# Transformer layers with windowed attention, state-space scan, expert lookup and gated attention

A Trainium2 kernel in raw Bass, and a series of changes to it. Each change is traced through the code, then its result is given.

The kernel runs a chain of stages (normalisation, projection, attention, state-space scan, expert lookup), each a block in which the engines run their own loops and meet only at semaphores. In `attention`, the tensor engine computes the scores of unit `i` into bank `i % 2`, transposes the exponentials into bank `2 + i % 2` and accumulates the product with the values in bank `4 + o`. The vector engine adds the bias and takes the minimum (`low`), applies `twice` where it is given (`count`), copies the transposed weights to `pt` (`put`) and divides by the sum (`out`); the scalar engine computes the exponential. The buffers `sb_`, `pr`, `pc` and `pt` have two slots, chosen by `i % 2`. The counts of `scored`, `least`, `expd`, `counted`, `turned`, `placed` and `mixed`, with `sunk` for the sinks, order the handovers, and the tensor and vector engines' loops are staggered over the units.

## The inputs

The reference program's inputs, by name, type and shape:

~~~text
x: float32 [1, 256, 1024]
meta_tokens: float32 [16, 1024]
norm1_g: float32 [1, 1024]
w_in: float32 [1, 1024, 1280]
q_norm_g: float32 [1, 64]
k_norm_g: float32 [1, 64]
attn_sinks: float32 [1, 8]
ssm_a_re: float32 [1, 32, 64]
ssm_a_im: float32 [1, 32, 64]
ssm_log_dt: float32 [1, 32]
ssm_b_re: float32 [1, 32, 64, 16]
ssm_b_im: float32 [1, 32, 64, 16]
ssm_c_re: float32 [1, 32, 16, 64]
ssm_c_im: float32 [1, 32, 16, 64]
ssm_d: float32 [1, 512]
ssm_glu_w: float32 [1, 512, 512]
ssm_glu_b: float32 [1, 512]
attn_out_g: float32 [1, 512]
ssm_out_g: float32 [1, 512]
w_out: float32 [1, 1024, 1024]
norm2_g: float32 [1, 1024]
peer_w_query: float32 [1, 1024, 2048]
peer_sub_keys: float32 [1, 8, 2, 128, 128]
peer_u: float32 [1, 16384, 1024]
peer_v: float32 [1, 16384, 1024]
ln_e_2: float32 [1, 1024]
w_in_e_2: float32 [1, 1024, 4096]
qkn_e_2: float32 [1, 4, 64]
lam_e_2: float32 [1, 4, 64]
subln_e_2: float32 [1, 128]
w_out_e_2: float32 [1, 1024, 1024]
ln_o_2: float32 [1, 1024]
w_in_o_2: float32 [1, 1024, 3864]
qkn_o_2: float32 [1, 6, 64]
phi_pe_2: float32 [1, 2, 32, 64]
phi_w1_2: float32 [1, 2, 2048, 128]
phi_w2_2: float32 [1, 2, 128, 64]
w_out_o_2: float32 [1, 1024, 1024]
~~~

## The kernel

This version passes the check below. Parts that the changes do not touch are left out, as marked.

~~~python
from contextlib import ExitStack
import numpy as np
import concourse.bass as bass
from concourse import mybir
ALU = mybir.AluOpType
ACT = mybir.ActivationFunctionType
AX = mybir.AxisListType
F32 = mybir.dt.float32
U32 = mybir.dt.uint32
P = 128
D = 1024
KT = D // P
SEQ = 256
QT = SEQ // P
META = 16
TOK = META + SEQ
DH = 64
W_HEADS = 8
EPS = 1e-6
MASKED = 1e30
LAM_INIT = 0.8 - 0.6
CHUNK = 512
RING = 4
SG = 32
SC = 16
SN = 64
ST = SG * SN // P
PH = 8
NKEY = 128
TOPK = 16
EXPERTS = NKEY * NKEY
TWO_PI = 2.0 * np.pi
TWO_PI_HI = 6.28125
TWO_PI_LO = TWO_PI - TWO_PI_HI
ROUND = 12582912.0
COLS = {}
_n = 0
for _name, _w in (("norm1", KT), ("mix", KT), ("ln_e", KT), ("ln_o", KT), ("norm2", KT), ("qn", 1), ("kn", 1),
                  ("qkn_e", 4), ("qkn_o", 6), ("lr", ST), ("li", ST), ("logdt", ST), ("ssm_d", 4),
                  ("cmp_row", 1), ("halfpi", 1)):
    COLS[_name] = (_n, _n + _w)
    _n += _w
NCOLS = _n
ROWS = {}
# ... lines 45 to 49 left out
NROWS = _n
CHUNKS = []
# ... lines 52 to 55 left out
FIRST = {}
for _i, (_m, _c, _) in enumerate(CHUNKS):
    FIRST.setdefault(_m, _i)
class Weights:
    def __init__(self, nc, ctx, dram):
        self.ring = ctx.enter_context(nc.sbuf_tensor("w_ring", [P, RING, KT, CHUNK], F32))
        self.loaded = [ctx.enter_context(nc.semaphore(f"w_loaded{i}")) for i in range(RING)]
        self.used = ctx.enter_context(nc.semaphore("w_used"))
# ... lines 64 to 75 left out
    def wait(self, pe, i):
        pe.wait_ge(self.loaded[i % RING], 16 * (i // RING + 1))
    def at(self, i, k, a, b):
        return self.ring[:, i % RING, k, a:b]
class Signal:
    def __init__(self, sem):
        self.sem, self.base, self.added = sem, 0, 0
    def add(self, n=1):
        self.added += n
        return self.sem, n
    def at(self, n):
        return self.sem, self.base + n
# ... lines 88 to 100 left out
def bc(ap, n):
    return ap.unsqueeze(2).to_broadcast([ap.shape[0], ap.shape[1], n])
def bm(ap, n):
    return ap.unsqueeze(1).to_broadcast([ap.shape[0], n, ap.shape[1]])
# ... lines 105 to 108 left out
class Stage:
# ... lines 110 to 113 left out
    def sb(self, name, shape, dt=F32):
        return self.ctx.enter_context(self.nc.sbuf_tensor(f"{self.name}_{name}", shape, dt))
    def sem(self, name):
        if name not in self.core.signals:
            self.core.signals[name] = Signal(self.core.enter_context(self.nc.semaphore(name)))
# ... lines 119 to 127 left out
def norm_transpose(nc, core, name, t, src, gain, groups, weights, freed, meta=None, first=None):
    G = max(groups, 1)
    w = D // G
    parts = [(src[:, q, :], P, META + q * P, q) for q in range(QT)]
    if meta is not None:
        parts.append((meta, META, 0, QT))
    NP = len(parts)
    with Stage(nc, name, core) as s:
# ... lines 136 to 138 left out
        rstd = s.sb("rstd", [P, NP * G])
        xn = s.sb("xn", [P, NP, D]) if groups else None
        summed, mean, root, normed, turned, placed, vchain, achain = (
            s.sem(x) for x in ("summed", "mean", "root", "normed", "turned", "placed", "vchain", "achain"))
        with nc.Block(no_gpsimd_drain=True) as block:
            @block.sync
            def _(sp):
                weights.load_until(sp, freed)
            @block.scalar
            def _(act):
                if groups:
                    ch = Chain(act, achain)
                    for a, rows, _, i in parts:
                        if first is not None:
                            act.wait_ge(first[i], 16)
                        for g in range(G):
                            ch.step(act.activation(sq[0:rows, 0:w], a[:, g * w:(g + 1) * w], ACT.Square,
                                                   accum_out=ss[0:rows, i * G + g:i * G + g + 1]))
                        act.sem_inc(*summed.add())
                        act.wait_ge(*mean.at(i + 1))
                        act.activation(rt[0:rows, i * G:(i + 1) * G], ss[0:rows, i * G:(i + 1) * G],
                                       ACT.Sqrt).then_inc(*root.add())
            @block.vector
            def _(dve):
                ch = Chain(dve, vchain)
                def place(n):
                    a, rows, c0, i = parts[n]
                    for h in range(2):
                        dve.wait_ge(*turned.at(2 * n + h + 1))
                        b = (2 * n + h) % 4
                        o = t.XT[:, 4 * h:4 * h + 4, c0:c0 + rows]
                        ps = t.PS[b][:, :].rearrange("p (k m) -> p k m", k=4)[:, :, 0:rows]
                        if gain is None:
                            dve.tensor_copy(o, ps).then_inc(*placed.add())
                        else:
                            dve.tensor_tensor(o, ps, bc(t.col(gain)[:, 4 * h:4 * h + 4], rows),
                                              ALU.mult).then_inc(*placed.add())
# ... lines 176 to 191 left out
            def _(pe):
                for n, (a, rows, _, i) in enumerate(parts):
                    if groups:
                        pe.wait_ge(*normed.at(G * (n + 1)))
                    for h in range(2):
                        u = 2 * n + h
                        if u >= 4:
                            pe.wait_ge(*placed.at(u - 3))
                        for k in range(4):
                            x = xn[0:rows, i, :] if groups else a
                            c = (4 * h + k) * P
                            ins = pe.transpose(t.PS[u % 4][:, k * P:k * P + rows], x[:, c:c + P],
                                               t.ident[0:rows, 0:rows])
                        ins.then_inc(*turned.add())
class HeadNorms:
    def __init__(self, s, groups):
# ... lines 208 to 228 left out
    def vector(self, dve, first, end):
        if self.chain is None:
            self.chain = Chain(dve, self.steps)
        ch = self.chain
# ... lines 233 to 244 left out
def project(nc, core, name, t, jobs, weights, freed, loads=(), ahead=None, norms=(), spans=None):
    with Stage(nc, name, core) as s:
        summed, out_v, out_a, landed = (s.sem(x) for x in ("summed", "out_v", "out_a", "landed"))
        ahead_v, ahead_a = ahead(s) if ahead is not None else (None, None)
        heads = HeadNorms(s, norms) if norms else None
        spans = spans or {}
        on_v = [j[4] == "add" or i % 2 == 0 for i, j in enumerate(jobs)]
        def copied(eng, i):
            if on_v[i]:
                eng.wait_ge(*out_v.at(sum(on_v[:i + 1])))
            else:
                eng.wait_ge(*out_a.at(i + 1 - sum(on_v[:i + 1])))
        with nc.Block(no_gpsimd_drain=True) as block:
            @block.sync
            def _(sp):
                for dst, src in loads:
                    sp.dma_start(dst, src).then_inc(*landed.add(16))
                weights.load_until(sp, freed)
                if loads:
                    sp.wait_ge(*landed.at(16 * len(loads)))
            @block.tensor
            def _(pe):
                for i, (pairs, rows, width, _, _, chunk, last) in enumerate(jobs):
                    if chunk is not None:
                        weights.wait(pe, chunk)
                    if i >= 6:
                        copied(pe, i - 6)
                    n = len(pairs)
                    for k, (a, b) in enumerate(pairs):
                        ins = pe.matmul(t.PS[i % 6][0:rows, 0:width], a, b, start=k == 0, stop=k == n - 1)
                    ins.then_inc(*summed.add())
                    if last:
                        pe.wait_ge(*summed.at(i + 1))
                        pe.sem_inc(weights.used, 1)
            @block.vector
            def _(dve):
                if ahead_v is not None:
                    ahead_v(dve)
                for i, (_, rows, width, dst, kind, _, _) in enumerate(jobs):
                    if on_v[i]:
                        dve.wait_ge(*summed.at(i + 1))
                        ps = t.PS[i % 6][0:rows, 0:width]
                        if kind == "add":
                            dve.tensor_tensor(dst, ps, dst, ALU.add).then_inc(*out_v.add())
                        else:
                            dve.tensor_copy(dst, ps).then_inc(*out_v.add())
                    if i in spans:
                        heads.vector(dve, *spans[i])
            @block.scalar
            def _(act):
                if ahead_a is not None:
                    ahead_a(act)
                for i, (_, rows, width, dst, kind, _, _) in enumerate(jobs):
                    if not on_v[i]:
                        act.wait_ge(*summed.at(i + 1))
                        act.activation(dst, t.PS[i % 6][0:rows, 0:width], ACT.Copy).then_inc(*out_a.add())
                    if i in spans:
                        heads.scalar(act, *spans[i], copied)
# ... lines 303 to 311 left out
def head_norm(nc, core, name, t, parts, weights, freed, ready=()):
    with Stage(nc, name, core) as s:
# ... lines 314 to 319 left out
        xn = s.sb("xn", [P, total, DH])
        squared, mean, root, normed, turned, placed, vchain = (
            s.sem(x) for x in ("squared", "mean", "root", "normed", "turned", "placed", "vchain"))
        offs = np.cumsum([0] + [a.shape[1] for a, _ in parts])
        turns = [(n, *x) for n, (_, tt) in enumerate(parts) for x in tt]
        todo = [n for n in range(len(parts)) if n not in ready]
        def normal(n):
            return parts[n][0] if n in ready else xn[0:parts[n][0].shape[0], offs[n]:offs[n + 1], :]
        doubled = s.sb("doubled", [P, max(1, sum(1 for x in turns if isinstance(x[1], tuple))), 2, DH])
        with nc.Block(no_gpsimd_drain=True) as block:
            @block.sync
            def _(sp):
                weights.load_until(sp, freed)
            @block.scalar
            def _(act):
                for i in range(len(todo) + 1):
                    if i < len(todo):
                        a = parts[todo[i]][0]
                        if i >= 2:
                            act.wait_ge(*mean.at(i - 1))
                        act.activation(sq[0:a.shape[0], i % 2, 0:a.shape[1], :], a,
                                       ACT.Square).then_inc(*squared.add())
                    if i and todo:
                        n = todo[i - 1]
                        rows, sl = parts[n][0].shape[0], slice(offs[n], offs[n + 1])
                        act.wait_ge(*mean.at(i))
                        act.activation(rt[0:rows, sl], ss[0:rows, sl], ACT.Sqrt).then_inc(*root.add())
            @block.vector
            def _(dve):
                ch = Chain(dve, vchain)
                count = {"doubled": 0, "turned": 0}
                def sums(n):
                    if n in ready:
# ... lines 353 to 359 left out
                def scale(n):
                    a, tt = parts[n]
                    rows, sl = a.shape[0], slice(offs[n], offs[n + 1])
                    if n not in ready:
                        dve.wait_ge(*root.at(todo.index(n) + 1))
                        ch.step(dve.reciprocal(rstd[0:rows, sl], rt[0:rows, sl]))
# ... lines 366 to 368 left out
                            ch.step(dve.tensor_copy(doubled[0:rows, count["doubled"]],
                                                    normal(n)[:, heads[0]:heads[0] + 1, :]
                                                    .to_broadcast([rows, 2, DH])))
                            count["doubled"] += 1
                    dve.sem_inc(*normed.add())
                def place(n):
                    rows = parts[n][0].shape[0]
                    for heads, gain, scaled, dst in parts[n][1]:
                        i = count["turned"]
                        dve.wait_ge(*turned.at(i + 1))
                        dve.tensor_scalar(dst, t.PS[i % 6][:, 0:rows], gain, -0.125 if scaled else 1.0, ALU.mult,
                                          ALU.mult).then_inc(*placed.add())
                        count["turned"] += 1
                for i in range(len(parts) + 2):
                    if i < len(parts):
                        sums(i)
                    if 1 <= i <= len(parts):
                        scale(i - 1)
                    if i >= 2:
                        place(i - 2)
            @block.tensor
            def _(pe):
                nd = 0
                for i, (n, heads, _, _, _) in enumerate(turns):
                    rows = parts[n][0].shape[0]
                    pe.wait_ge(*normed.at(n + 1))
                    if i >= 6:
                        pe.wait_ge(*placed.at(i - 5))
                    if isinstance(heads, tuple):
                        x = doubled[0:rows, nd].rearrange("p a d -> p (a d)")
                        nd += 1
                    else:
                        x = normal(n)[:, heads:heads + 2, :].rearrange("p a d -> p (a d)")
                    pe.transpose(t.PS[i % 6][:, 0:rows], x, t.ident[0:rows, 0:rows]).then_inc(*turned.add())
def attention(nc, core, name, t, units, outs, weights, freed, bias, sinks=None, twice=None):
    NU = len(units)
    with Stage(nc, name, core) as s:
        WM = max(sum(k.shape[1] for k, _ in u[1]) for u in units)
        sb_ = s.sb("s", [P, 2, WM])
        pr = s.sb("p", [P, 2, WM])
        pc = s.sb("pc", [P, 2, WM]) if twice is not None else pr
        mn = s.sb("mn", [P, NU])
        den = s.sb("den", [P, NU])
        dsk = s.sb("dsk", [P, NU])
        rden = s.sb("rden", [P, NU])
        pt = s.sb("pt", [P, 2, 3, P])
        scored, least, expd, sunk, counted, turned, placed, mixed, written, vch = (
            s.sem(x) for x in ("scored", "least", "expd", "sunk", "counted", "turned", "placed", "mixed",
                               "written", "vch"))
        last = {}
        first_u = {}
        for i, u in enumerate(units):
            last[u[3]] = i
            first_u.setdefault(u[3], i)
        order = sorted(last)
        assert len(order) <= 4
        with nc.Block(no_gpsimd_drain=True) as block:
            @block.sync
            def _(sp):
                weights.load_until(sp, freed)
            @block.tensor
            def _(pe):
                def scores(i):
                    q, keys = units[i][0], units[i][1]
                    if i >= 2:
                        pe.wait_ge(*least.at(i - 1))
                    c = 0
                    for n, (k, _) in enumerate(keys):
                        w = k.shape[1]
                        ins = pe.matmul(t.PS[i % 2][:, c:c + w], q, k, start=True, stop=True)
                        c += w
                    ins.then_inc(*scored.add())
                def turn(i):
                    pe.wait_ge(*(counted if twice is not None else expd).at(i + 1))
                    if i >= 2:
                        pe.wait_ge(*placed.at(i - 1))
                    c = 0
                    for n, (k, _) in enumerate(units[i][1]):
                        w = k.shape[1]
                        ins = pe.transpose(t.PS[2 + i % 2][0:w, n * P:(n + 1) * P], pc[:, i % 2, c:c + w],
                                           t.ident[:, :])
                        c += w
                    ins.then_inc(*turned.add())
                def mix(i):
                    _, keys, _, o, (c0, c1) = units[i]
                    pe.wait_ge(*placed.at(i + 1))
                    for n, (k, v) in enumerate(keys):
                        w = k.shape[1]
                        ins = pe.matmul(t.PS[4 + o][:, c0:c1], pt[0:w, i % 2, n, :], v, start=n == 0,
                                        stop=n == len(keys) - 1)
                    ins.then_inc(*mixed.add())
                for i in range(NU + 2):
                    if i < NU:
                        scores(i)
                    if 1 <= i <= NU:
                        turn(i - 1)
                    if i >= 2:
                        mix(i - 2)
            @block.vector
            def _(dve):
                ch = Chain(dve, vch)
                def low(i):
                    _, keys, bcols, _, _ = units[i]
                    w = sum(k.shape[1] for k, _ in keys)
                    dve.wait_ge(*scored.at(i + 1))
                    if i >= 2:
                        dve.wait_ge(*expd.at(i - 1))
                    start = float(3e38) if sinks is None else sinks(i)
                    dve.tensor_tensor_reduce(sb_[:, i % 2, 0:w], t.PS[i % 2][:, 0:w], bias(i), 1.0, start,
                                             ALU.add, ALU.min, mn[:, i:i + 1]).then_inc(*least.add())
                def count(i):
                    w = sum(k.shape[1] for k, _ in units[i][1])
                    dve.wait_ge(*expd.at(i + 1))
                    if i >= 2:
                        dve.wait_ge(*turned.at(i - 1))
                    dve.tensor_tensor_reduce(pc[:, i % 2, 0:w], pr[:, i % 2, 0:w], twice(i), 1.0, 0.0,
                                             ALU.mult, ALU.add, den[:, i:i + 1]).then_inc(*counted.add())
                def put(i):
                    keys = units[i][1]
                    dve.wait_ge(*turned.at(i + 1))
                    if i >= 2:
                        dve.wait_ge(*mixed.at(i - 1))
                    full = [n for n, (k, _) in enumerate(keys) if k.shape[1] == P]
                    part = [n for n, (k, _) in enumerate(keys) if k.shape[1] < P]
                    ops = []
                    if full:
                        ops.append((pt[:, i % 2, 0:len(full), :],
                                    t.PS[2 + i % 2][:, 0:len(full) * P].rearrange("p (n m) -> p n m", m=P)))
                    for n in part:
                        w = keys[n][0].shape[1]
                        ops.append((pt[0:w, i % 2, n, :], t.PS[2 + i % 2][0:w, n * P:(n + 1) * P]))
                    for a, b in ops[:-1]:
                        ch.step(dve.tensor_copy(a, b))
                    dve.tensor_copy(*ops[-1]).then_inc(*placed.add())
                def out(o):
                    dst, rows = outs[o]
                    a, b = first_u[o], last[o] + 1
                    dve.wait_ge(*expd.at(b))
                    if sinks is not None:
                        dve.wait_ge(*sunk.at(b))
                        ch.step(dve.tensor_tensor(den[:, a:b], den[:, a:b], dsk[:, a:b], ALU.add))
                    if twice is not None:
                        dve.wait_ge(*counted.at(b))
                    ch.step(dve.reciprocal(rden[:, a:b], den[:, a:b]))
                    if rows is not None:
                        ch.step(dve.tensor_scalar(rden[:, a:b], rden[:, a:b], rows, None, ALU.mult))
                    dve.wait_ge(*mixed.at(b))
                    w = dst.shape[2]
                    ps = t.PS[4 + o][:, 0:(b - a) * w].rearrange("p (h d) -> p h d", d=w)
                    dve.tensor_tensor(dst, ps, bc(rden[:, a:b], w), ALU.mult).then_inc(*written.add())
                for i in range(NU + 2):
                    if i < NU:
                        low(i)
                    if twice is not None and 1 <= i <= NU:
                        count(i - 1)
                    if 1 <= i <= NU:
                        put(i - 1)
                    for o in order:
                        if i == last[o] + 2:
                            out(o)
            @block.scalar
            def _(act):
                for i in range(NU):
                    w = sum(k.shape[1] for k, _ in units[i][1])
                    act.wait_ge(*least.at(i + 1))
                    if i >= 2:
                        act.wait_ge(*(counted if twice is not None else turned).at(i - 1))
                    kw = {} if twice is not None else {"accum_out": den[:, i:i + 1]}
                    act.activation(pr[:, i % 2, 0:w], sb_[:, i % 2, 0:w], ACT.Exp, bias=mn[:, i:i + 1],
                                   scale=-1.0, **kw).then_inc(*expd.add())
                    if sinks is not None:
                        act.activation(dsk[:, i:i + 1], sinks(i), ACT.Exp, bias=mn[:, i:i + 1],
                                       scale=-1.0).then_inc(*sunk.add())
class SsmTables:
    def __init__(self, s, t, late):
        self.t, self.late = t, late
        self.COS, self.SIN = s.sb("cos", [P, ST, TOK]), s.sb("sin", [P, ST, TOK])
        sm = s.sb("small", [P, 14, ST])
        (self.dt, self.th, self.mag, self.cth, self.sth, self.nr, self.ni, self.den, self.cfr, self.cfi, self.u1,
         self.u2, self.frac, self.kk) = (sm[:, i, :] for i in range(14))
    def work(self, s):
        t = self.t
        lr, li, COS, SIN = t.col("lr"), t.col("li"), self.COS, self.SIN
        wv = SIN
        dt_, th, mag, nr, ni, den, u1, u2, frac, kk = (self.dt, self.th, self.mag, self.nr, self.ni, self.den,
                                                       self.u1, self.u2, self.frac, self.kk)
        dts, turns_out, sines, tch = (s.sem(x) for x in ("dts", "turns_out", "sines", "tch"))
        def vector(dve):
            ch = Chain(dve, tch)
            dve.wait_ge(*dts.at(1))
            ch.step(dve.tensor_tensor(th, li, dt_, ALU.mult))
            dve.tensor_tensor(u1, lr, dt_, ALU.mult).then_inc(*turns_out.add())
            ch.step(dve.tensor_scalar(kk, th, 1.0 / TWO_PI, ROUND, ALU.mult, ALU.add))
            ch.step(dve.tensor_scalar(kk, kk, ROUND, None, ALU.subtract))
            ch.step(dve.scalar_tensor_tensor(frac, kk, -TWO_PI_HI, th, ALU.mult, ALU.add))
            ch.step(dve.scalar_tensor_tensor(frac, kk, -TWO_PI_LO, frac, ALU.mult, ALU.add))
            ch.step(dve.tensor_scalar(frac, frac, 1.0 / TWO_PI, None, ALU.mult))
            dve.wait_ge(self.late, 16 * 2)
            ch.step(dve.tensor_tensor(wv[:, :, :], bc(frac, TOK), bm(t.row("time"), ST), ALU.mult))
            ch.step(dve.tensor_scalar(COS[:, :, :], wv[:, :, :], ROUND, ROUND, ALU.add, ALU.subtract))
            ch.step(dve.tensor_tensor(wv[:, :, :], wv[:, :, :], COS[:, :, :], ALU.subtract))
            dve.scalar_tensor_tensor(COS[:, :, :], wv[:, :, :], -1.0, wv[:, :, :], ALU.mult,
                                     ALU.max).then_inc(*turns_out.add())
            dve.wait_ge(*sines.at(2))
            dve.wait_ge(*dts.at(2))
# ... lines 574 to 585 left out
        def scalar(act):
            act.activation(dt_, t.col("logdt"), ACT.Exp).then_inc(*dts.add())
            act.wait_ge(*turns_out.at(1))
            act.activation(mag, u1, ACT.Exp).then_inc(*dts.add())
            act.wait_ge(*turns_out.at(2))
            act.activation(SIN[:, :, :], wv[:, :, :], ACT.Sin, scale=6.283185).then_inc(*sines.add())
            act.activation(COS[:, :, :], COS[:, :, :], ACT.Sin, bias=t.col("halfpi"),
                           scale=-6.283185).then_inc(*sines.add())
        return vector, scalar
def ssm(nc, core, t, tb, weights, freed):
    with Stage(nc, "ssm", core) as s:
# ... lines 597 to 615 left out
        with nc.Block(no_gpsimd_drain=True) as block:
            @block.sync
            def _(sp):
                for a, b in ((br, "b_re"), (bi, "b_im"), (cr, "c_re"), (ci, "c_im")):
                    sp.dma_start(a[:, :, :], t.dram[b]).then_inc(*loaded.add(16))
                sp.dma_start(glu_w[:, :, :], t.dram["glu_w"].rearrange("(k p) n -> p k n", p=P)
                             ).then_inc(*loaded.add(16))
                weights.load_until(sp, freed)
            @block.scalar
            def _(act):
                for q in range(QT):
                    act.wait_ge(*summed.at(ST + 1))
                    act.activation(z[:, q, :], t.PS[4 + q][:, :], ACT.Gelu).then_inc(*geld.add())
                for q in range(QT):
                    act.wait_ge(*biased.at(q + 1))
                    act.activation(gl[:, q, :], gl[:, q, :], ACT.Sigmoid).then_inc(*sigd.add())
            @block.vector
            def _(dve):
# ... lines 634 to 649 left out
                def rotate(j):
# ... lines 651 to 654 left out
                    PR, PI = t.PS[2 * b][:, 0:TOK], t.PS[2 * b + 1][:, 0:TOK]
# ... lines 656 to 690 left out
            def _(pool):
                def turn(j):
                    b = j % 2
                    pool.wait_ge(*scanned.at(2 * j + 2))
                    if j >= 2:
                        pool.wait_ge(*summed.at(j))
                    pool.tensor_tensor(g4[:, b, 2, :], SIN[:, j, META:], r2[:, b, 0, META:], ALU.mult)
                    pool.tensor_tensor(g4[:, b, 3, :], COS[:, j, META:], r2[:, b, 1, META:],
                                       ALU.mult).then_inc(*turned_p.add())
                for j in range(ST + 1):
                    if j < ST:
                        b = j % 2
                        pool.wait_ge(*rotated.at(4 * j + 4))
                        if j >= 2:
                            pool.wait_ge(*scanned.at(2 * j - 2))
                        pool.tensor_tensor(v2[:, b, 0, :], m4[:, b, 0, :], m4[:, b, 1, :], ALU.add)
                        pool.tensor_tensor(v2[:, b, 1, :], m4[:, b, 2, :], m4[:, b, 3, :],
                                           ALU.subtract).then_inc(*added.add())
                    if j:
                        turn(j - 1)
            @block.tensor
            def _(pe):
# ... lines 713 to 727 left out
                def out(j):
                    b = j % 2
                    pe.wait_ge(*turned_v.at(2 * j + 2))
                    pe.wait_ge(*turned_p.at(j + 1))
                    if j == 0:
                        pe.wait_ge(*coefs.at(2))
                    for q in range(QT):
                        for x, c in ((0, cpr), (1, cnr), (2, cni), (3, cni)):
                            ins = pe.matmul(t.PS[4 + q][:, 2 * SC * j:2 * SC * (j + 1)],
                                            g4[:, b, x, q * P:(q + 1) * P], c[:, j, :], start=False,
                                            stop=x == 3, skip_group_check=True)
                    ins.then_inc(*summed.add())
# ... lines 740 to 755 left out
def peer(nc, core, t, S, weights, freed, loads, ahead):
    NI = QT * PH
    RU, RV, RD = 7, 7, 3
    PER = CHUNK // (2 * P)
    with Stage(nc, "peer", core) as s:
# ... lines 761 to 783 left out
        A = s.sb("A", [P, NI, TOPK])
# ... lines 785 to 787 left out
        def vslot(n):
            i = n % RV
            return vr[:, i, :] if i < RV - QT else t.mixed[:, i - (RV - QT), :]
        vch, chosen, expd, dotted, geld, acted, diagd, spent, total = (
            s.sem(x) for x in ("vch", "chosen", "expd", "dotted", "geld", "acted", "diagd", "spent", "total"))
        ul = [s.sem(f"u_loaded{i}") for i in range(RU)]
        vl = [s.sem(f"v_loaded{i}") for i in range(RV)]
        with nc.Block(no_gpsimd_drain=True) as block:
            @block.sync
            def _(sp):
                sp.dma_start(keys[:, :, :], t.dram["keys"]).then_inc(*keys_in.add(16))
                weights.load_until(sp, freed)
                for dst, src in loads:
                    sp.dma_start(dst, src).then_inc(*landed.add(16))
                sp.wait_ge(*landed.at(16 * len(loads)))
            @block.vector
            def _(dve):
# ... lines 805 to 816 left out
                def best_pairs(it):
                    ch.mark(dve.tensor_copy(fi[:, :, :], iu[:, :, :]))
                    ch.step(dve.tensor_tensor(cand[:, :, :], bc(v[:, 0, :], TOPK), bm(v[:, 1, :], TOPK), ALU.add))
                    if it >= 2:
                        dve.wait_ge(*expd.at(it - 1))
                    scs = sc[:, it % 2, :]
                    top16(scs, cu[:, :], cand[:, :, :].rearrange("p a b -> p (a b)"), TOPK * TOPK)
# ... lines 824 to 842 left out
                def dot(it):
                    q = it // PH
                    for k in range(TOPK):
# ... lines 846 to 849 left out
                        if k % 4 == 2 and it + 2 < NI:
                            choice[k // 4](it + 2)
                    dve.wait_ge(*expd.at(it + 1))
                    ch.step(dve.reciprocal(rden[:, it:it + 1], den[:, it:it + 1]))
                    dve.wait_ge(*geld.at(it + 1))
# ... lines 855 to 870 left out
            def _(act):
                def weigh(it):
                    act.wait_ge(*chosen.at(it + 1))
                    act.activation(ex[:, it, :], sc[:, it % 2, :], ACT.Exp, bias=nm[:, it:it + 1],
                                   accum_out=den[:, it:it + 1]).then_inc(*expd.add())
                def copy_scores(h):
                    for side in range(2):
# ... lines 878 to 973 left out
def even_gates(nc, core, t, pj, o3, weights, freed):
    with Stage(nc, "egate", core) as s:
# ... lines 976 to 982 left out
        with nc.Block(no_gpsimd_drain=True) as block:
            @block.sync
            def _(sp):
                weights.load_until(sp, freed)
            @block.scalar
            def _(act):
                act.wait_ge(*lams.at(1))
                act.activation(le[:, 0:2], le[:, 0:2], ACT.Exp).then_inc(*lexp.add())
                act.wait_ge(*squared.at(1))
                act.activation(sq[:, :, :], ob[:, :, :], ACT.Square).then_inc(*mean.add())
                for c in (1536, 3584):
                    act.activation(pj[:, :, c:c + 512], pj[:, :, c:c + 512], ACT.Silu).then_inc(*sgz.add())
                act.wait_ge(*squared.at(2))
                act.activation(rt[:, :], ss[:, :], ACT.Sqrt).then_inc(*root.add())
# ... lines 997 to 1029 left out
            def _(sp):
                weights.load_until(sp, freed)
            @block.scalar
            def _(act):
                act.activation(gt[:, :, :].rearrange("p (q h) c -> p q (h c)", q=QT), pj[:, :, 3840:3864],
                               ACT.Sigmoid).then_inc(*opened.add())
                for c in (1536, 3328):
                    act.activation(pj[:, :, c:c + 512], pj[:, :, c:c + 512], ACT.Silu).then_inc(*opened.add())
            @block.vector
            def _(dve):
                ch = Chain(dve, vch)
                br = [b[:, :, :, :].rearrange("p q h d -> p (q h) d") for b in branches]
                dve.wait_ge(*opened.at(1))
                ch.step(dve.tensor_tensor(acc[:, :, :], br[0], gt[:, :, 0:1].to_broadcast([P, QT * 8, DH]), ALU.mult))
                for c in (1, 2):
                    ch.step(dve.tensor_tensor(tmp[:, :, :], br[c], gt[:, :, c:c + 1].to_broadcast([P, QT * 8, DH]),
                                              ALU.mult))
                    ch.step(dve.tensor_tensor(acc[:, :, :], acc[:, :, :], tmp[:, :, :], ALU.add))
                dve.wait_ge(*opened.at(3))
                ch.step(dve.tensor_tensor(t.mixed[:, :, 0:512], t.mixed[:, :, 0:512], pj[:, :, 1536:2048],
                                          ALU.mult))
                ch.step(dve.tensor_tensor(t.mixed[:, :, 512:], acc[:, :, :].rearrange("p (q h) d -> p q (h d)", q=QT),
                                          pj[:, :, 3328:3840], ALU.mult))
def compress(nc, core, t, pj, ck, weights, freed):
    NC = 15
    with Stage(nc, "cmp", core) as s:
# ... lines 1056 to 1059 left out
        KC = s.sb("KC", [P, 4, SEQ])
        pcol = s.sb("pcol", [P, 2])
        hid = s.sb("hid", [P, 2, 2 * NC])
        loaded, doubled, turned, placed, hidden, pcopied, active, done, vch = (
            s.sem(x) for x in ("loaded", "doubled", "turned", "placed", "hidden", "pcopied", "active", "done",
                               "vch"))
        with nc.Block(no_gpsimd_drain=True) as block:
            @block.sync
            def _(sp):
                sp.dma_start(w1[:, :, :, :], t.dram["phi_w1"]).then_inc(*loaded.add(16))
                sp.dma_start(w2[:, :, :], t.dram["phi_w2"]).then_inc(*loaded.add(16))
                sp.dma_start(pe_t[:, :, :], t.dram["phi_pe"]).then_inc(*loaded.add(16))
                weights.load_until(sp, freed)
            @block.vector
            def _(dve):
# ... lines 1075 to 1080 left out
                for i in range(QT * 4):
                    q, a = divmod(i, 4)
                    dve.wait_ge(*turned.at(i + 1))
                    ps = t.PS[i % 4]
                    dve.tensor_copy(KC[0:DH, a, q * P:(q + 1) * P], ps[0:DH, 0:P]).then_inc(*placed.add())
                    if q == 0:
                        dve.tensor_copy(KC[DH:P, a, 0:P - 1], ps[DH:P, 1:P]).then_inc(*placed.add())
                    else:
                        dve.tensor_copy(KC[DH:P, a, q * P - 1:(q + 1) * P - 1], ps[DH:P, 0:P]).then_inc(*placed.add())
                dve.wait_ge(*hidden.at(1))
# ... lines 1091 to 1094 left out
            def _(pe):
                pe.wait_ge(*doubled.at(1))
                for i in range(QT * 4):
# ... lines 1098 to 1100 left out
                    pe.transpose(t.PS[i % 4][:, 0:P], dbl[:, q, a].rearrange("p x d -> p (x d)"),
                                 t.ident[:, :]).then_inc(*turned.add())
                pe.wait_ge(*loaded.at(48))
                for x in range(2):
# ... lines 1105 to 1122 left out
            def _(act):
                act.wait_ge(*hidden.at(2))
                act.wait_ge(*pcopied.at(1))
                for x in range(2):
                    act.activation(hid[:, x, :], t.PS[5][:, x * 2 * NC:(x + 1) * 2 * NC], ACT.Silu,
                                   bias=pcol[:, x:x + 1]).then_inc(*active.add())
class Tensors:
    def col(self, name):
# ... lines 1131 to 1135 left out
def build(nc, dram, out):
    t = Tensors()
    t.dram = dram
    with Core() as core:
        def sb(name, shape, dt=F32):
            return core.enter_context(nc.sbuf_tensor(name, shape, dt))
        t.PS = [core.enter_context(nc.psum_tensor(f"bank{i}", [P, 512], F32)) for i in range(8)]
# ... lines 1143 to 1147 left out
        t.mixed = sb("mixed", [P, QT, D])
        t.bias = sb("alibi", [P, 8, 2 * P])
        t.window = sb("window", [P, 2 * P + META])
        t.count = sb("count", [P, 2 * P])
        t.cbias = sb("cbias", [P, QT, 8, 15])
        w = Weights(nc, core, dram)
        base = core.enter_context(nc.semaphore("constants_loaded"))
        late = core.enter_context(nc.semaphore("rows_loaded"))
        toks = [core.enter_context(nc.semaphore(f"tokens_loaded{i}")) for i in range(3)]
        def save(src):
            saved = core.enter_context(nc.semaphore("saved"))
            with nc.Block(no_gpsimd_drain=True) as block:
                @block.sync
                def _(sp):
                    sp.dma_start(out.rearrange("(q p) d -> p q d", p=P), src).then_inc(saved, 16)
                    sp.wait_ge(saved, 16)
# ... lines 1164 to 1167 left out
                def _(sp):
                    sp.dma_start(xm[:, :], dram["meta_tokens"]).then_inc(toks[2], 16)
                    for q in range(QT):
                        sp.dma_start(t.X[:, q, :], dram["x"][q * P:(q + 1) * P, :]).then_inc(toks[q], 16)
                    w.load_until(sp, 0)
                @block.scalar
                def _(act):
                    for a, n in ((t.ident[:, :], "ident"), (t.cols[:, :], "cols")):
                        act.dma_start(a, dram[n]).then_inc(base, 16)
                    for a, n in ((t.rows[:, :], "rows"), (t.window[:, :], "window")):
                        act.dma_start(a, dram[n]).then_inc(late, 16)
                    act.wait_ge(base, 16 * 2)
            norm_transpose(nc, core, "n1", t, t.X, "norm1", 1, w, 0, meta=xm[:, :], first=toks)
        with Stage(nc, "fu", core) as s0:
            t.uT = s0.sb("uT", [P, 4, TOK])
            tables = SsmTables(s0, t, late)
            with Stage(nc, "fb", core) as s1:
# ... lines 1185 to 1198 left out
                for a in range(4):
                    i, c = (1, 256 + a * P) if a < 2 else (2, (a - 2) * P)
                    jobs.append(([(w.at(i, k, c, c + P), t.XT[:, k, :]) for k in range(KT)], P, TOK, t.uT[:, a, :],
                                 "copy", i, a in (1, 3)))
                project(nc, core, "p1", t, jobs, w, 3, ahead=tables.work)
                with Stage(nc, "att1", core) as s2:
# ... lines 1205 to 1215 left out
                    negated = core.enter_context(nc.semaphore("sinks_negated"))
                    with nc.Block(no_gpsimd_drain=True) as block:
                        @block.vector
                        def _(dve):
                            dve.tensor_scalar(nsink[:, :], t.row("sinks"), -1.0, None, ALU.mult).then_inc(negated, 1)
# ... lines 1221 to 1228 left out
                    attention(nc, core, "a1", t, units,
                              [(t.mixed[:, q, 0:512].rearrange("p (h d) -> p h d", d=DH), None) for q in range(QT)],
                              w, 3, lambda i: t.window[:, P:] if i < 8 else t.window[:, :],
                              sinks=lambda i: nsink[:, i % 8:i % 8 + 1])
            ssm(nc, core, t, tables, w, 3)
        norm_transpose(nc, core, "n2", t, t.mixed, "mix", 2, w, 3)
        project(nc, core, "p2", t, natural_jobs(t, w, "w_out", t.X, "add"), w, 5)
        with Stage(nc, "px", core) as s1:
            t.HN = s1.sb("HN", [P, QT, D])
            S = s1.sb("S", [P, QT, 2 * PH, NKEY])
# ... lines 1239 to 1259 left out
            peer(nc, core, t, S, w, 9,
                 [(t.bias[:, :, :], dram["alibi"]), (t.count[:, :], dram["count"]),
                  (t.cbias[:, :, :, :], dram["cbias"])], tokens_normed)
        def pairs_of(src, c, gain, scaled, dst):
            return [(src[:, q, c:c + 512].rearrange("p (h d) -> p h d", d=DH),
                     [(2 * a, gain, scaled, dst[:, a, q * P:(q + 1) * P]) for a in range(4)]) for q in range(QT)]
        def heads_of(src, starts):
            return [(src[:, q, c:c + (P if c > 2560 else 512)].rearrange("p (h d) -> p h d", d=DH),
                     QT * (c // CHUNK) + q) for c in starts for q in range(QT)]
        def causal(Qt, Kt, Vs, vcol, width, of_out, cols_of, kv=None, vw=DH):
            units = []
            for q in range(QT):
                for h in range(8):
                    b = DH * (h % 2)
                    g = h // 2 if kv is None else kv(h)
                    ks = [(Kt[b:b + DH, g, n * P:(n + 1) * P], Vs[:, n, vcol(h):vcol(h) + vw])
                          for n in range(q + 1)]
                    units.append((Qt[b:b + DH, h // 2, q * P:(q + 1) * P], ks, None, of_out(q, h), cols_of(h)))
            return units
        hcols = lambda h: (h * DH, (h + 1) * DH)
        alibi = lambda i, s=lambda h: h: t.bias[:, s(i % 8), P:] if i < 8 else t.bias[:, s(i % 8), :]
        f = FIRST["w_in_e"]
        norm_transpose(nc, core, "n4", t, t.X, "ln_e", 1, w, f)
        with Stage(nc, "ev", core) as s1:
# ... lines 1284 to 1287 left out
            with Stage(nc, "ev1", core) as s2:
                T = [s2.sb(f"T{i}", [P, 4, SEQ]) for i in range(2)]
# ... lines 1290 to 1295 left out
            with Stage(nc, "ev2", core) as s2:
                o3 = s2.sb("o3", [P, QT, 8, 2 * DH])
                T = [s2.sb(f"T{i}", [P, 4, SEQ]) for i in range(2)]
# ... lines 1299 to 1310 left out
        with Stage(nc, "od", core) as s1:
            pj = s1.sb("proj", [P, QT, 3864])
            O = [s1.sb(f"O{i}", [P, QT, 8, DH]) for i in range(3)]
# ... lines 1314 to 1316 left out
            with Stage(nc, "od1", core) as s2:
                T = [s2.sb(f"T{i}", [P, 4, SEQ]) for i in range(2)]
# ... lines 1319 to 1324 left out
            with Stage(nc, "od2", core) as s2:
                QD = s2.sb("QD", [P, 4, SEQ])
                KS, KW = s2.sb("KS", [P, 2, SEQ]), s2.sb("KW", [P, 2, SEQ])
                KC = s2.sb("KC", [P, 2, 15])
# ... lines 1329 to 1415 left out
def kernel(**inputs):
# ... lines 1417 to 1420 left out
    dram = {k: nc.dram_tensor(f"in_{k}", a.shape, mybir.dt.from_np(a.dtype), kind="ExternalInput").ap()
            for k, a in arrays.items()}
    out = nc.dram_tensor("out", (SEQ, D), F32, kind="ExternalOutput").ap()
# ... lines 1424 to 1427 left out
~~~

## The check

Each version is built for the chip and then run in the instruction-level simulator with its race detector on. The run must end, and the outputs must be finite and agree with the reference within bounds. A version can fail by a data race (a PSUM bank conflict among them), a semaphore race, a deadlock, NaN or inf, wrong values, a read of memory that it has not written, or a refusal by the build. The simulator fills memory that was never written with NaN and refuses most reads of bytes that still belong to an earlier tile.

## Change 1, to the kernel above

~~~diff
--- before.py
+++ after.py
@@ -521,10 +521,10 @@
                         low(i)
                     if twice is not None and 1 <= i <= NU:
                         count(i - 1)
-                    if 1 <= i <= NU:
-                        put(i - 1)
+                    if 2 <= i <= NU + 1:
+                        put(i - 2)
                     for o in order:
-                        if i == last[o] + 2:
+                        if i == last[o] + 3:
                             out(o)
             @block.scalar
             def _(act):
~~~

In `attention`, the vector engine's loop now calls `put(i - 2)` instead of `put(i - 1)` and calls `out(o)` at `last[o] + 3` instead of `last[o] + 2`. Two things are to be checked: whether `mix`'s wait on `placed` can be met before `low` waits on a `scored` that comes after it, and whether `range(NU + 2)` reaches `last[o] + 3` for every `o`.

In pass `i` the tensor engine issues `scores(i)`, `turn(i - 1)` and `mix(i - 2)`. That `mix` waits for `placed.at(i - 1)`, which `put(i - 2)` raises in vector pass `i`, between `low(i)` and `low(i + 1)`. `low(i)` needs `scores(i)`, issued ahead of this `mix`, and `put(i - 2)` needs `turn(i - 2)` from tensor pass `i - 1`. The wait on `placed` is met, and `put(NU - 1)` runs at `i = NU + 1`.

`range(NU + 2)` ends at `NU + 1`. The last unit has index `NU - 1`, so its `o` has `last[o] = NU - 1`, and `i == last[o] + 3` asks for `NU + 2`. That `out(o)` is never emitted. Nothing in `attention` waits on `written`, so the block still ends.

In call `"a1"` each `out` fills one `t.mixed[:, q, 0:512]`, and one `q` stays unfilled. `norm_transpose(nc, core, "n2", t, t.mixed, "mix", 2, w, 3)` then runs `ACT.Square` with `w = D // G = 512` on both `q`. For `g = 0` it reads those 512 columns unwritten.

Verdict: it reads memory that it has not written, or goes out of bounds.

Result: the version read memory that it had not written, or went out of bounds.

~~~text
RuntimeError: Attempt to read data for sbuf tensor mixed (id: 11) accessed memory that's uninitialized
~~~

## Change 2, to the kernel above

~~~diff
--- before.py
+++ after.py
@@ -402,11 +402,12 @@
                     pe.transpose(t.PS[i % 6][:, 0:rows], x, t.ident[0:rows, 0:rows]).then_inc(*turned.add())
 def attention(nc, core, name, t, units, outs, weights, freed, bias, sinks=None, twice=None):
     NU = len(units)
+    R = 3
     with Stage(nc, name, core) as s:
         WM = max(sum(k.shape[1] for k, _ in u[1]) for u in units)
-        sb_ = s.sb("s", [P, 2, WM])
-        pr = s.sb("p", [P, 2, WM])
-        pc = s.sb("pc", [P, 2, WM]) if twice is not None else pr
+        sb_ = s.sb("s", [P, R, WM])
+        pr = s.sb("p", [P, R, WM])
+        pc = s.sb("pc", [P, R, WM]) if twice is not None else pr
         mn = s.sb("mn", [P, NU])
         den = s.sb("den", [P, NU])
         dsk = s.sb("dsk", [P, NU])
@@ -445,7 +446,7 @@
                     c = 0
                     for n, (k, _) in enumerate(units[i][1]):
                         w = k.shape[1]
-                        ins = pe.transpose(t.PS[2 + i % 2][0:w, n * P:(n + 1) * P], pc[:, i % 2, c:c + w],
+                        ins = pe.transpose(t.PS[2 + i % 2][0:w, n * P:(n + 1) * P], pc[:, i % R, c:c + w],
                                            t.ident[:, :])
                         c += w
                     ins.then_inc(*turned.add())
@@ -471,17 +472,17 @@
                     _, keys, bcols, _, _ = units[i]
                     w = sum(k.shape[1] for k, _ in keys)
                     dve.wait_ge(*scored.at(i + 1))
-                    if i >= 2:
-                        dve.wait_ge(*expd.at(i - 1))
+                    if i >= R:
+                        dve.wait_ge(*expd.at(i - R + 1))
                     start = float(3e38) if sinks is None else sinks(i)
-                    dve.tensor_tensor_reduce(sb_[:, i % 2, 0:w], t.PS[i % 2][:, 0:w], bias(i), 1.0, start,
+                    dve.tensor_tensor_reduce(sb_[:, i % R, 0:w], t.PS[i % 2][:, 0:w], bias(i), 1.0, start,
                                              ALU.add, ALU.min, mn[:, i:i + 1]).then_inc(*least.add())
                 def count(i):
                     w = sum(k.shape[1] for k, _ in units[i][1])
                     dve.wait_ge(*expd.at(i + 1))
-                    if i >= 2:
-                        dve.wait_ge(*turned.at(i - 1))
-                    dve.tensor_tensor_reduce(pc[:, i % 2, 0:w], pr[:, i % 2, 0:w], twice(i), 1.0, 0.0,
+                    if i >= R:
+                        dve.wait_ge(*turned.at(i - R + 1))
+                    dve.tensor_tensor_reduce(pc[:, i % R, 0:w], pr[:, i % R, 0:w], twice(i), 1.0, 0.0,
                                              ALU.mult, ALU.add, den[:, i:i + 1]).then_inc(*counted.add())
                 def put(i):
                     keys = units[i][1]
@@ -516,25 +517,25 @@
                     w = dst.shape[2]
                     ps = t.PS[4 + o][:, 0:(b - a) * w].rearrange("p (h d) -> p h d", d=w)
                     dve.tensor_tensor(dst, ps, bc(rden[:, a:b], w), ALU.mult).then_inc(*written.add())
-                for i in range(NU + 2):
+                for i in range(NU + 3):
                     if i < NU:
                         low(i)
                     if twice is not None and 1 <= i <= NU:
                         count(i - 1)
-                    if 1 <= i <= NU:
-                        put(i - 1)
+                    if 2 <= i <= NU + 1:
+                        put(i - 2)
                     for o in order:
-                        if i == last[o] + 2:
+                        if i == last[o] + 3:
                             out(o)
             @block.scalar
             def _(act):
                 for i in range(NU):
                     w = sum(k.shape[1] for k, _ in units[i][1])
                     act.wait_ge(*least.at(i + 1))
-                    if i >= 2:
-                        act.wait_ge(*(counted if twice is not None else turned).at(i - 1))
+                    if i >= R:
+                        act.wait_ge(*(counted if twice is not None else turned).at(i - R + 1))
                     kw = {} if twice is not None else {"accum_out": den[:, i:i + 1]}
-                    act.activation(pr[:, i % 2, 0:w], sb_[:, i % 2, 0:w], ACT.Exp, bias=mn[:, i:i + 1],
+                    act.activation(pr[:, i % R, 0:w], sb_[:, i % R, 0:w], ACT.Exp, bias=mn[:, i:i + 1],
                                    scale=-1.0, **kw).then_inc(*expd.add())
                     if sinks is not None:
                         act.activation(dsk[:, i:i + 1], sinks(i), ACT.Exp, bias=mn[:, i:i + 1],
~~~

In `attention`, `sb_`, `pr` and `pc` get `R = 3` slots with waits rewritten in terms of `R`, and the vector engine runs `put` and `out` one iteration later in a loop of `NU + 3`. Two things are to be checked: whether each wait at `i - R + 1` covers the last reader of slot `i % R`, and whether the tensor engine's unchanged `mix(i - 2)` can get `placed` before `low` needs later `scored`.

Slot `i % 3` was last held by unit `i - 3`. `low(i)` overwrites `sb_`, whose reader is the exponential of unit `i - 3`, after `expd.at(i - 2)`, which counts units 0 to `i - 3`. The exponential of unit `i` overwrites `pr` after `turned.at(i - 2)`, or after `counted.at(i - 2)` where `count(i - 3)` is the reader. `count(i)` overwrites `pc` after `turned.at(i - 2)`. The Trainium skill, page "TensorE: Matmul & The Clock Gate", states that matmuls, transposes among them, complete in program order, so the increment on a unit's last transpose covers the earlier ones. Every wait covers the slot's last reader.

`mix(i - 2)`, in tensor pass `i`, waits for `placed.at(i - 1)` from `put(i - 2)`, in vector pass `i`. Before it, `low(i)` needs `scores(i)`, issued ahead of that `mix`; the `put` needs `turn(i - 2)` and `mix(i - 4)` from earlier tensor passes. So `placed` rises before `low(i + 1)` asks for more. The last `out` falls at `NU + 2`, inside `range(NU + 3)`.

Verdict: it passes the check.

Result: the version passed the check.

## Change 3, on top of change 2

~~~diff
--- before.py
+++ after.py
@@ -458,13 +458,13 @@
                         ins = pe.matmul(t.PS[4 + o][:, c0:c1], pt[0:w, i % 2, n, :], v, start=n == 0,
                                         stop=n == len(keys) - 1)
                     ins.then_inc(*mixed.add())
-                for i in range(NU + 2):
+                for i in range(NU + 3):
                     if i < NU:
                         scores(i)
-                    if 1 <= i <= NU:
-                        turn(i - 1)
-                    if i >= 2:
-                        mix(i - 2)
+                    if 2 <= i <= NU + 1:
+                        turn(i - 2)
+                    if i >= 3:
+                        mix(i - 3)
             @block.vector
             def _(dve):
                 ch = Chain(dve, vch)
~~~

In `attention`, the tensor engine's loop runs `turn` and `mix` one iteration later, as `turn(i - 2)` and `mix(i - 3)`, over `range(NU + 3)`. Two things are to be checked: whether the last units' `turn` and `mix` still run and release `out`'s wait on `mixed`, and whether `scores`, `turn` and `mix` in their new order wait only on `least`, `expd`, `counted` and `placed` increments that can already come.

`range(NU + 3)` ends at `NU + 2`, so `turn(NU - 1)` runs at `NU + 1` and `mix(NU - 1)` at `NU + 2`. For an output whose last unit is `L`, `out` stands in vector pass `L + 3` and waits for `mix(L)`, in tensor pass `L + 3`. That `mix` needs `put(L)` from vector pass `L + 2`, and `turn(L + 1)` ahead of it needs `put(L - 1)` and the exponential or `count(L + 1)`, also from vector pass `L + 2`. `mixed` is released for every `out`.

In tensor pass `i`, `scores(i)` needs `low(i - 2)`. `turn(i - 2)` needs the exponential or `count(i - 2)`, in vector pass `i - 1`, and `put(i - 4)`. `mix(i - 3)` needs `put(i - 3)`, in vector pass `i - 1`. The exponential of unit `i - 2` needs `low(i - 2)` and, with three slots, a `turned` or `counted` of unit `i - 5`. Tensor pass `i` thus needs only vector passes up to `i - 1`, while vector pass `i` needs tensor passes up to `i`. No circle can close.

Verdict: it passes the check.

Result: the version passed the check.

## Change 4, on top of change 3

~~~diff
--- before.py
+++ after.py
@@ -446,7 +446,7 @@
                     c = 0
                     for n, (k, _) in enumerate(units[i][1]):
                         w = k.shape[1]
-                        ins = pe.transpose(t.PS[2 + i % 2][0:w, n * P:(n + 1) * P], pc[:, i % R, c:c + w],
+                        ins = pe.transpose(t.PS[2 + i % 2][0:w, n * P:(n + 1) * P], pc[:, i % 2, c:c + w],
                                            t.ident[:, :])
                         c += w
                     ins.then_inc(*turned.add())
~~~

In `attention`, the transpose in `turn` indexes `pc` by `i % 2` instead of `i % R`, with `R` still 3 elsewhere. Two things are to be checked: whether the waits at `i - R + 1` on `turned` keep a writer out of the slot that `turn` reads, and whether the slot of `pc` that `turn(i)` reads is the one that the exponential or `count` wrote for unit `i`.

Call `"a1"` gives no `twice`, so `pc` is `pr`. The scalar engine writes `pr[:, i % R, 0:w]`: units 0, 1, 2, 3 go to slots 0, 1, 2, 0. `turn` now reads `pc[:, i % 2, c:c + w]`: units 0, 1, 2 read slots 0, 1, 0. Unit 3's exponential waits for `turned.at(i - R + 1)`, which is `turned.at(1)`, so only `turn(0)` is known to be done. `turn(2)` reads the same slot 0 and waits for `expd.at(3)`, the exponentials of units 0 to 2, and `placed.at(1)`.

Unit 3's exponential also needs `low(3)`, hence `scores(3)`, which the tensor engine issues in pass 3; `turn(2)` comes in pass 4. No wait orders the write of slot 0 against that read, in either direction. This is a data race on `pr`.

At the second place, unit 2's exponentials lie in slot 2, but `turn(2)` transposes slot 0, which holds unit 0's or unit 3's. Those values are wrong too, but outputs are compared after the run, and the race detector meets the unordered pair during it.

Verdict: it fails with a data race.

Result: the version failed with a data race.

~~~text
RaceCondition: Single-core race (core 0)
WRITE(a1_p) without proper synchronization with prior op READ(a1_p) which is PE instruction #127, but this WRITE is only synchronized with PE instructions through #120.
Prior Instruction I-606 :  PE Matmult wait:S[placed]>=21 out=[dt.float32@bank2_set:[[512, 128], [1, 128]]] in=[dt.float32@ident_set:[[128, 128], [1, 128]], dt.float32@a1_p_set:[[816, 128], [1, 128]]] start_tensor_calc=True stop_tensor_calc=True is_transpose=True tile_size=(128, 128) tile_position=(0, 0) 
Current Instruction I-916 : ACT Activation wait:S[turned]>=21 out=[dt.float32@a1_p_set:[[816, 128], [1, 144]], dt.float32@a1_den_set+3:[[16, 128], [1, 1]]] in=[dt.float32@a1_s_set:[[816, 128], [1, 144]], dt.float32@a1_mn_set+3:[[16, 128], [1, 1]], -1, 0] func=ActivationFunctionType.Exp  update:S[expd]++1
~~~
